# A change to a kernel

A Trainium2 kernel in Tile for eight cores. Each change is traced through the code before it is run; then its result is given, and at the end why.

## The inputs

From the reference program:

~~~python
D_MODEL = 1024
BATCH = 1
SEQ = 1024
DEPTH = 1
D_MIX = D_MODEL
MLA_HEADS = 4
MLA_NOPE = 128
MLA_ROPE = 64
MLA_QK = MLA_NOPE + MLA_ROPE
MLA_V = 128
MLA_Q_LORA = 384
MLA_KV_LORA = 256
DIFF_HEADS = 4
DIFF_DQK = 64
DIFF_DV = 2 * DIFF_DQK
IN_MLA = MLA_Q_LORA + MLA_KV_LORA + MLA_ROPE
IN_DIFF_Q = DIFF_HEADS * 2 * DIFF_DQK
IN_DIFF_V = DIFF_HEADS * DIFF_DV
IN_COLS = IN_MLA + 2 * IN_DIFF_Q + IN_DIFF_V
ROPE_THETA = 10000.0
Q_BLOCK = 128
RMS_EPS = 1e-6
PEER_HEADS = 8
PEER_NKEYS = 128
PEER_EXPERTS = PEER_NKEYS * PEER_NKEYS
PEER_DK_HALF = 128
PEER_TOPK = 16
PEER_CHUNK = 128
ADA_INIT = 0.2
kernel_name = "hybrid_mla_diffattn_peer_adaln"
_drawn_inputs = setup_float32
def setup_float32(seed: int = 0) -> dict:
    key = jax.random.key(0)
    keys = iter(jax.random.split(key, 40))
    def nrm(shape, scale):
        return jax.random.normal(next(keys), shape, jnp.float32) * scale
    def gain(shape):
        return 1.0 + nrm(shape, 0.02)
    L = DEPTH
    return {
        'x': nrm((BATCH, SEQ, D_MODEL), 1.0),
        'c': nrm((BATCH, D_MODEL), 1.0),
        'ada_w': nrm((L, D_MODEL, 6 * D_MODEL), ADA_INIT * D_MODEL ** -0.5),
        'ada_b': nrm((L, 6 * D_MODEL), 0.02),
        'norm1_g': gain((L, D_MODEL)),
        'w_in': nrm((L, D_MODEL, IN_COLS), D_MODEL ** -0.5),
        'mla_q_lat_g': gain((L, MLA_Q_LORA)),
        'mla_w_q_up': nrm((L, MLA_Q_LORA, MLA_HEADS * MLA_QK), MLA_Q_LORA ** -0.5),
        'mla_kv_lat_g': gain((L, MLA_KV_LORA)),
        'mla_w_kv_up': nrm((L, MLA_KV_LORA, MLA_HEADS * (MLA_NOPE + MLA_V)), MLA_KV_LORA ** -0.5),
        'mla_q_g': gain((L, MLA_QK)),
        'mla_k_g': gain((L, MLA_QK)),
        'diff_q_g': gain((L, DIFF_DQK)),
        'diff_k_g': gain((L, DIFF_DQK)),
        'diff_lq1': nrm((L, DIFF_DQK), 0.1),
        'diff_lk1': nrm((L, DIFF_DQK), 0.1),
        'diff_lq2': nrm((L, DIFF_DQK), 0.1),
        'diff_lk2': nrm((L, DIFF_DQK), 0.1),
        'diff_subln_g': gain((L, DIFF_DV)),
        'w_out': nrm((L, D_MIX, D_MODEL), D_MIX ** -0.5),
        'norm2_g': gain((L, D_MODEL)),
        'peer_w_q': nrm((L, D_MODEL, PEER_HEADS * 2 * PEER_DK_HALF), D_MODEL ** -0.5),
        'peer_sub_keys': nrm((L, PEER_HEADS, 2, PEER_NKEYS, PEER_DK_HALF), PEER_DK_HALF ** -0.5),
        'peer_u': nrm((L, PEER_EXPERTS, D_MODEL), D_MODEL ** -0.5),
        'peer_v': nrm((L, PEER_EXPERTS, D_MODEL), PEER_HEADS ** -0.5),
    }
def setup_float32(seed=0):
    import zlib
    import numpy as np
    out = dict(_drawn_inputs(seed))
    spreads = {}
    factors = {'ada_b': 3.459,
     'norm1_g': 8.0,
     'mla_q_lat_g': 8.0,
     'mla_w_q_up': 6.224,
     'mla_kv_lat_g': 8.0,
     'mla_w_kv_up': 3.774,
     'mla_q_g': 8.0,
     'mla_k_g': 8.0,
     'diff_q_g': 8.0,
     'diff_k_g': 8.0,
     'diff_lq1': 64.0,
     'diff_lk1': 8.0,
     'diff_lq2': 8.0,
     'diff_lk2': 4.58,
     'diff_subln_g': 59.139,
     'norm2_g': 8.0,
     'peer_u': 2.927}
    for name, (base, spread) in spreads.items():
        noise = np.random.default_rng([zlib.crc32(name.encode()), seed]).standard_normal(out[name].shape)
        drawn = base * np.exp(spread * noise) if base else spread * noise
        out[name] = __import__('jax').numpy.asarray(drawn.astype(out[name].dtype))
    for name, factor in factors.items():
        out[name] = (out[name] * factor).astype(out[name].dtype)
    return out
def setup_inputs():
    return {k: jnp.asarray(v).astype(jnp.bfloat16) for k, v in setup_float32(0).items()}
~~~

## The kernel

This version passes the check below. Parts that the changes do not touch are left out, as marked.

~~~python
import math
import numpy as np
from concourse import mybir
import concourse.bass as bass
from concourse.masks import make_identity
F32 = mybir.dt.float32
BF = mybir.dt.bfloat16
FH = mybir.dt.float16
I32 = mybir.dt.int32
ALU = mybir.AluOpType
AF = mybir.ActivationFunctionType
AX = mybir.AxisListType
# ... lines 13 to 15 left out
EPS = 1e-6
# ... lines 17 to 22 left out
        "peer_v": (None, ALLC, None),
    }
def rope_np():
    half = 32
# ... lines 27 to 32 stand in the diff
    DI = mybir.DependencyInfo
    SYNC = DI(mybir.DependencyClass.Sync, mybir.DependencyReason.DATA)
    NOSYNC = DI(mybir.DependencyClass.NoSync, mybir.DependencyReason.DATA)
    def after(bi, other, how=SYNC):
# ... lines 37 to 41 left out
            after(bi, chain[-2])
        chain.append(bi)
    def exchange(dst, src, stream=None, **kw):
        with tc.collective(replica_groups=G, shared_outs=[dst], sems=1, stream=stream) as cc:
# ... lines 46 to 51 stand in the diff
        def us(shape, dt=F32):
            return pp.tile(shape, dt, name="us", tag="us", bufs=2)
        def sm(shape, dt=F32):
            return pp.tile(shape, dt, name="sm", tag="sm", bufs=2)
        idF = per.tile([128, 128], F32, name="idF")
        idB = per.tile([128, 128], BF, name="idB")
        idH = per.tile([128, 128], FH, name="idH")
        make_identity(nc, idF[:])
        V.tensor_copy(idB[:], idF[:])
        V.tensor_copy(idH[:], idF[:])
        maskB = per.tile([128, 128], BF, name="maskB")
        PO.memset(maskB[:], 0.0)
        PO.affine_select(out=maskB[:], in_=maskB[:], compare_op=ALU.is_ge, fill=-1.0e30, base=0,
# ... lines 65 to 70 left out
        PO.iota(iotaI[:], [[1, 128]], base=0, channel_multiplier=0)
# ... lines 72 to 74 left out
        PO.memset(mhalf[:], -0.5)
        x2T = per.tile([128, 8, 128], F32, name="x2T")
        h2T = per.tile([128, 2, 8, 64], FH, name="h2T")
        modall = per.tile([128, 8, 6], F32, name="modall")
        prm = per.tile([128, 38], F32, name="prm")
# ... lines 80 to 84 left out
        mu = tc.alloc_tile_pool(name="mu", bufs=1, side="left")
        uT = mu.tile([128, 8, 16, 128], BF, name="uT")
        mg = tc.alloc_tile_pool(name="mg", bufs=1, side="left")
        fr = tc.alloc_tile_pool(name="front", bufs=1, side="right")
        f1 = tc.alloc_tile_pool(name="front1", bufs=1, side="left")
        if True:
            crow = f1.tile([8, 128], BF, name="crow")
# ... lines 92 to 94 left out
            prow = f1.tile([30, 128], BF, name="prow")
            for h in range(3):
                a_ = mg.tile([128, 8, 256], BF, name="ada", tag="ust", bufs=8)
# ... lines 98 to 105 left out
            SY.dma_start(out=prow[29:30, :], in_=ins["mla_k_g"][0:1, 0:128])
            xt = f1.tile([128, 1024], BF, name="xt")
            xo = fr.tile([128, 1024], BF, name="xo")
            pid = PO.partition_id()
# ... lines 110 to 115 stand in the diff
                PO.dma_start(out=gq[:, i, :], in_=src.to_broadcast([128, 64]))
            w_in_v = ins["w_in"][0].rearrange("(b p) n -> p b n", p=128)
            wqu = f1.tile([128, 3, 768], BF, name="wqu")
            wku = f1.tile([128, 2, 1024], BF, name="wku")
# ... lines 120 to 127 left out
            lq = f1.tile([128, 4, 64], BF, name="lq")
            for i, nm in enumerate(("diff_lq1", "diff_lk1", "diff_lq2", "diff_lk2")):
                PO.dma_start(out=lq[:, i, :], in_=ins[nm][0:1, :].to_broadcast([128, 64]))
            for i in range(2):
                PO.dma_start(out=xo[64 * i:64 * i + 64, :], in_=ins["x"][0, bass.ds(pid * 64 + 512 * i, 64), :])
            u_v = ins["peer_u"][0].rearrange("(n p) d -> p n d", p=128)
            w_out_v = ins["w_out"][0].rearrange("(b p) n -> p b n", p=128)
            sk_rows = fr.tile([128, 16, 128], BF, name="sk_rows")
            psc = sm([128, 8], BF)
            PE.transpose(psc[:], crow[:], idB[0:8, 0:8])
            silu = f1.tile([128, 8], FH, name="silu")
            S.activation(silu[:], psc[:], AF.Silu)
            psm = sm([128, 6])
            for b in range(6):
                for k in range(8):
                    PE.matmul(psm[:, b:b + 1], lhsT=ada[b // 2][:, k, (b % 2) * 128:(b % 2) * 128 + 128], rhs=silu[:, k:k + 1],
                              start=(k == 0), stop=(k == 7))
            ps = sm([128, 30], BF)
            PE.transpose(ps[:], prow[:], idB[0:30, 0:30])
            V.tensor_copy(prm[:, 0:30], ps[:])
            adab, n1g, n2g = prm[:, 0:6], prm[:, 6:14], prm[:, 14:22]
            modm = fr.tile([128, 6], F32, name="modm")
# ... lines 150 to 152 left out
            sh1, sc1, g1, sh2, sc2, g2 = [mod[:, 8 * i:8 * i + 8] for i in range(6)]
            st = f1.tile([128, 64], F32, name="st")
            tt = f1.tile([128, 64], F32, name="tt")
            def f4(w, tag):
                shape, dt = [128, w], F32
                return f1.tile(list(shape), dt, name="f4", tag=tag, bufs=1)
# ... lines 159 to 166 stand in the diff
                                op0=ALU.mult, op1=ALU.add)
                for _ in range(2):
                    V.scalar_tensor_tensor(out=t, in0=x, scalar=-0.5, in1=y, op0=ALU.mult, op1=ALU.mult)
                    V.tensor_mul(t, t, y)
                    V.scalar_tensor_tensor(out=y, in0=t, scalar=1.5, in1=y, op0=ALU.add, op1=ALU.mult)
            xh = f1.tile([128, 1024], FH, name="xh")
            S.activation(xh[:], xt[:], AF.Square, scale=1.0 / 32.0, accum_out=st[:, 0:1])
# ... lines 174 to 176 left out
            for b in range(8):
                PE.transpose(psx[b // 4][:, b % 4, :], xh[:, b * 128:(b + 1) * 128], idH[:])
            a1 = f1.tile([128, 8], F32, name="a1")
            V.scalar_tensor_tensor(out=a1[:], in0=sc1, scalar=1.0, in1=n1g, op0=ALU.add, op1=ALU.mult)
            hT = f1.tile([128, 8, 128], FH, name="hT")
            for b in range(4):
                V.tensor_scalar(out=hT[:, b, :], in0=psx[0][:, b, :], scalar1=a1[:, b:b + 1],
                                scalar2=sh1[:, b:b + 1], op0=ALU.mult, op1=ALU.add)
                S.activation(hT[:, 4 + b, :], psx[1][:, b, :], AF.Identity, bias=sh1[:, 4 + b:5 + b],
                             scale=a1[:, 4 + b:5 + b])
            lamt = f1.tile([128, 8], F32, name="lamt")
            jk = f1.tile([128, 704], BF, name="jk")
            for i in range(2):
                V.scalar_tensor_tensor(out=jk[:, 0:64], in0=lq[:, 2 * i, :], scalar=1.0, in1=lq[:, 2 * i + 1, :],
# ... lines 191 to 198 stand in the diff
            scl = (0.125, 1.0, 192.0 ** -0.5, 1.0)
            for i in range(4):
                V.tensor_scalar(out=gs[:, i, :], in0=gq[:, i, :], scalar1=scl[i], scalar2=None, op0=ALU.mult)
            cosb = rope[:, 0:32].unsqueeze(1).to_broadcast([128, 4, 32])
            sinb = rope[:, 32:64].unsqueeze(1).to_broadcast([128, 4, 32])
            V.tensor_mul(Cg[:, :, 0:32], gs[:, :, 0:32], cosb)
            V.tensor_mul(Cg[:, :, 32:64], gs[:, :, 32:64], cosb)
            V.tensor_mul(Sg[:, :, 32:64], gs[:, :, 0:32], sinb)
            V.tensor_mul(Sg[:, :, 0:32], gs[:, :, 32:64], sinb)
            V.tensor_scalar(out=Sg[:, :, 0:32], in0=Sg[:, :, 0:32], scalar1=-1.0, scalar2=None, op0=ALU.mult)
# ... lines 209 to 223 stand in the diff
            ropeo = f1.tile([128, 5, 64], FH, name="ropeo")
            dqk = f1.tile([128, 16, 64], FH, name="dqk")
            pe = f1.tile([128, 5, 64], F32, name="pe")
            def do_rope(out, xin, n, ci, eng):
                m1 = f1.tile([128, 512], F32, name="rm", tag="rm", bufs=4)
                m2 = f1.tile([128, 512], F32, name="rm", tag="rm", bufs=4)
                m1v = m1[:, 0:n * 64].rearrange("p (h d) -> p h d", h=n)
                m2v = m2[:, 0:n * 64].rearrange("p (h d) -> p h d", h=n)
                cb = Cg[:, ci:ci + 1, :].to_broadcast([128, n, 64])
                sa = Sg[:, ci:ci + 1, 0:32].to_broadcast([128, n, 32])
                sb = Sg[:, ci:ci + 1, 32:64].to_broadcast([128, n, 32])
                eng.tensor_mul(m1v, xin, cb)
                eng.tensor_mul(m2v[:, :, 0:32], xin[:, :, 32:64], sa)
# ... lines 237 to 242 left out
            def diff_norm(w, pD, eng):
                sd = f1.tile([128, 512], F32, name="sd", tag="sd", bufs=2)
                S.activation(sd[:], pD[:], AF.Square, scale=1.0 / 8.0)
                a = 32 + 8 * w
                V.tensor_reduce(out=st[:, a:a + 8], in_=sd[:].rearrange("p (h d) -> p h d", h=8), axis=AX.X, op=ALU.add)
                pDv = pD[:].rearrange("p (h d) -> p h d", h=8)
                rsqrt_newton(st[:, a + 16:a + 24], st[:, a:a + 8], tt[:, a:a + 8])
                xd = f1.tile([128, 512], F32, name="xd", tag="sd", bufs=2)
# ... lines 251 to 272 left out
            def fill_u(e, eng):
                if e // 2 not in ut:
                    load_u(e // 2)
                t = ut[e // 2]
                pu = us([128, 8, 128], BF)
                for b in range(8):
                    PE.transpose(pu[:, b, :], t[:, e % 2, b * 128:(b + 1) * 128], idB[:])
                if eng is V:
                    V.tensor_copy(uT[:, :, e, :], pu[:])
                else:
                    S.copy(uT[:, :, e, :], pu[:])
# ... lines 284 to 295 left out
            rcv = fr.tile([128, 8, SL], FH, name="rcv")
            with tc.manual_schedule(engines={ET.PE}):
# ... lines 298 to 347 left out
                V.tensor_tensor(out=kn[:], in0=pKv[:, :, 0:128],
                                in1=st[:, 28:32].unsqueeze(2).to_broadcast([128, 4, 128]), op=ALU.mult)
                S.copy(snd[:, 0:4, 256:384].bitcast(BF), pKv[:, :, 128:256])
# ... lines 351 to 353 left out
                S.copy(snd[:, 4:8, 256:384].bitcast(BF), pV[:].rearrange("p (h d) -> p h d", h=4))
                tr4([qn[:, h, :] for h in range(4)], 0, 0, scale=qkg[:, 0:1])
# ... lines 356 to 359 left out
                for h in range(5):
                    PE.transpose(pr_[:, h, :], ropeo[:, h, :], idH[:])
                V.tensor_copy(snd[0:64, 0:4, 384:512], pr_[:, 0:4, :])
                S.copy(snd[0:64, 0:4, 512:640], pr_[:, 4:5, :].to_broadcast([64, 4, 128]))
                tr4([dqf[:, 4 + h, :] for h in range(4)], 4, 1)
                exchange(rcv[:], snd[:], rearrange="R p S f -> S p R f")
                for e in range(7):
                    fill_u(e, V if e % 2 else S)
                fill_x()
        f1.release()
        gaT = [mg.tile([128, 2, 8, 8, 16], BF, name="ga", tag="ust", bufs=8) for _ in range(8)]
        at = tc.alloc_tile_pool(name="attn", bufs=1, side="right", reuse_waits="tile")
        if True:
            w_out = at.tile([128, 8, 1024], BF, name="w_out")
            for i in range(4):
                bulk(w_out[:, 2 * i:2 * i + 2, :], w_out_v[:, 2 * i:2 * i + 2, :])
# ... lines 376 to 414 stand in the diff
                        o = o_.St[w][:, c0 * 128:c1 * 128]
                        if w == 0:
                            PE.matmul(o, lhsT=q0m[:, qi, :], rhs=rcv[:, c0:c1, 128:256], start=True, stop=False)
                            PE.matmul(o, lhsT=rcv[:, qi, 384:512], rhs=rcv[:, c0:c1, 512:640],
                                      start=False, stop=not last)
                        else:
                            PE.matmul(o, lhsT=q1m[:, qi, :], rhs=rcv[:, c0:c1, 128:256], start=True, stop=not last)
# ... lines 422 to 445 stand in the diff
                    pt = sm([128, 4, 128])
# ... lines 447 to 472 stand in the diff
            def mix(snd2):
                mixT = at.tile([128, 8, 64], BF, name="mixT", tag="mixT", bufs=1)
                exchange(mixT[:], snd2[:], rearrange="R p S f -> S p R f")
                return mixT
            rs = {}
            def res1(h, mixT):
                pX = sm([128, 8, 64])
                for b in range(8):
                    for k in range(8):
                        PE.matmul(pX[:, b, :], lhsT=w_out[:, k, b * 128:(b + 1) * 128], rhs=mixT[:, k, :],
                                  start=(k == 0), stop=(k == 7))
                x2v = x2T[:, :, 64 * h:64 * h + 64]
                t1 = rs["t1"] = at.tile([128, 8, 64], F32, name="t1", tag="t1")
                V.tensor_tensor(out=t1[:], in0=pX[:], in1=bd(g1), op=ALU.mult)
# ... lines 487 to 492 stand in the diff
                pss = sm([128, 64])
# ... lines 494 to 505 stand in the diff
                pu = us([128, 512])
                for k in range(8):
# ... lines 508 to 588 stand in the diff
        fr.release()
        if True:
            lTs = []
            Grs = []
            bk = tc.alloc_tile_pool(name="back", bufs=1, side="right", reuse_waits="tile")
            keys = {}
            def tkA(h):
                qT = bk.tile([128, 16, 64], FH, name="qT", tag="qT", bufs=1)
                pq = big([128, 16, 64])
                for hp in range(16):
                    for k in range(8):
                        PE.matmul(pq[:, hp, :], lhsT=wq[:, k, hp * 128:(hp + 1) * 128], rhs=h2T[:, h, k, :],
                                  start=(k == 0), stop=(k == 7))
                S.copy(qT[:], pq[:])
                keys[h] = qT
            def tkB(h):
                qT = keys[h]
                v16 = bk.tile([128, 8, 16], F32, name="v16", tag="v16")
                pS = big([128, 8, 128])
                for hh in range(2):
                    for j in range(8):
                        hp = 8 * hh + j
                        PE.matmul(pS[64 * hh:64 * hh + 64, j, :], lhsT=qT[:, hp, :], rhs=skT[:, hp, :],
                                  start=True, stop=True)
                key = bk.tile([128, 8, 128], F32, name="key", tag="x2k")
                V.scalar_tensor_tensor(out=key[:].bitcast(I32), in0=pS[:].bitcast(I32),
                                       scalar=-128, in1=iotaI[:].unsqueeze(1).to_broadcast([128, 8, 128]),
# ... lines 616 to 631 left out
                eid = bk.tile([128, 4, 50], I32, name="eid", tag="eid")
                o = 0
                for a0, a1_, nb in ((0, 1, 16), (1, 2, 8), (2, 3, 5), (3, 4, 4), (4, 5, 3), (5, 8, 2), (8, 16, 1)):
                    na = a1_ - a0
                    for t, d, op in ((vv, cand, ALU.add), (ii, eid, ALU.bitwise_or)):
                        if nb == 1:
                            V.tensor_tensor(out=d[:, :, o:o + na], in0=t[:, :, 0, a0:a1_],
                                            in1=t[:, :, 1, 0:1].to_broadcast([128, 4, na]), op=op)
                        else:
                            for i, a in enumerate(range(a0, a1_)):
                                V.tensor_tensor(out=d[:, :, o + nb * i:o + nb * i + nb],
                                                in0=t[:, :, 0, a:a + 1].to_broadcast([128, 4, nb]),
                                                in1=t[:, :, 1, 0:nb], op=op)
                    o += na * nb
                mx = bk.tile([128, 4], F32, name="mx", tag="mx")
                V.tensor_scalar(out=mx[:], in0=cand[:, :, 0], scalar1=2.0 ** -6, scalar2=None, op0=ALU.add)
                pk_ = bk.tile([128, 4, 50], F32, name="pk_", tag="pk_")
                V.tensor_tensor(out=cand[:], in0=cand[:], in1=mx[:].unsqueeze(2).to_broadcast([128, 4, 50]),
                                op=ALU.subtract)
                V.scalar_tensor_tensor(out=pk_[:].bitcast(I32), in0=cand[:].bitcast(I32), scalar=-16384, in1=eid[:],
                                       op0=ALU.bitwise_and, op1=ALU.bitwise_or)
                pick = bk.tile([128, 4, 16], F32, name="pick", tag="pick")
                kt = bk.tile([128, 4, 50], F32, name="kt2", tag="kt")
# ... lines 655 to 660 left out
                pki = pick[:].rearrange("p h k -> p (h k)").bitcast(I32)
                tmpi = bk.tile([128, 3, 64], I32, name="tmpi", tag="tmpi")
                V.tensor_scalar(out=tmpi[:, 0, :], in0=pki, scalar1=16383, scalar2=7, op0=ALU.bitwise_and,
# ... lines 664 to 670 stand in the diff
                tmpi, lst = keys[h]
                pex = bk.tile([128, 4, 16], F32, name="pex", tag="pex")
                S.activation(pex[:], tmpi[:, 2, :].bitcast(F32).rearrange("p (h k) -> p h k", h=4), AF.Exp)
                zz = bk.tile([128, 8], F32, name="zz", tag="zz")
                V.tensor_reduce(out=zz[:, 0:4], in_=pex[:], axis=AX.X, op=ALU.add)
                V.reciprocal(zz[:, 4:8], zz[:, 0:4])
                V.tensor_tensor(out=lst[:, 2, :].rearrange("p (h k) -> p h k", h=4), in0=pex[:],
                                in1=zz[:, 4:8].unsqueeze(2).to_broadcast([128, 4, 16]), op=ALU.mult)
                keys[h] = lst
            def tkC(h):
                lst = keys[h]
                plt = sm([128, 3, 64])
                for i in range(3):
                    for hh in range(2):
                        r_ = slice(64 * hh, 64 * hh + 64)
                        PE.transpose(plt[r_, i, :], lst[r_, i, :], idF[r_, r_])
                lT = bk.tile([128, 3, 64], BF, name="lT", tag="lT", bufs=2)
# ... lines 688 to 691 left out
            iotaT = bk.tile([128, 128, 8], BF, name="iotaT")
            V.tensor_copy(iotaT[:], iotaB[:].unsqueeze(2).to_broadcast([128, 128, 8]))
            def gD(h, g):
                lT = lTs[h]
                Ah = bk.tile([128, 128, 8], BF, name="Ah", tag="Ah", bufs=2)
                Bh = bk.tile([128, 128, 8], BF, name="Bh", tag="Bh", bufs=2)
                def row(i):
                    return lT[:, i:i + 1, 8 * g:8 * g + 8].to_broadcast([128, 128, 8])
# ... lines 700 to 703 left out
            def gP(h, g):
                if g % 2 == 0:
                    cur["Gs"] = bk.tile([128, 8, 16, 16], BF, name="Gs", tag="Gs", bufs=2)
# ... lines 707 to 709 left out
                for c in range(2):
                    pg = sm([128, 4, 128])
                    for q in range(4):
                        PE.matmul(pg[:, q, :], lhsT=Bh[:, :, 4 * c + q], rhs=Ah[:, :, 4 * c + q], start=True, stop=True)
                    o = 8 * (g % 2) + 4 * c
                    S.copy(Gsv[:, o:o + 4, :], pg[:])
                if g % 2 == 1:
                    Gr = bk.tile([128, 8, 256], BF, name="Gr", tag="Gr", bufs=4)
                    exchange(Gr[:], Gs[:].rearrange("p s i t -> p s (i t)"), stream="g", rearrange="R p S f -> S p R f")
# ... lines 719 to 736 stand in the diff
                vS = per.tile([128, 16, 1024], BF, name="vS", tag="A")
                v_v = ins["peer_v"][0].rearrange("(n p) d -> p n d", p=128)
                for i in range(8):
# ... lines 740 to 743 left out
            def vpre(p):
                Gv = Grs[p][:].rearrange("p r (e t) -> p e r t", e=16)
                for i in range(8):
                    gap = gaT[i][:, :, p, :, :]
                    V.tensor_tensor(out=gap, in0=gap, in1=Gv[:, 2 * i:2 * i + 2, :, :], op=ALU.mult)
                py = big([128, 1024])
                ys = bk.tile([128, 1024], BF, name="ys", tag="ys", bufs=2)
                yr = bk.tile([16, 1024], BF, name="yr", tag="yr", bufs=2)
                vt[p] = py, ys, yr
            def vmm(p, hf, e0, e1):
                py = vt[p][0]
                for e in range(e0, e1):
                    PE.matmul(py[:, hf * 512:(hf + 1) * 512], lhsT=gaT[e // 2][:, e % 2, p, :, :],
                              rhs=vS_[0][:, e, hf * 512:(hf + 1) * 512], start=(e == 0), stop=(e == 15))
            def vys(p, hf):
                py, ys, _ = vt[p]
                V.tensor_tensor(out=ys[:, hf * 512:(hf + 1) * 512], in0=py[:, hf * 512:(hf + 1) * 512],
                                in1=g2f[:, hf * 512:(hf + 1) * 512], op=ALU.mult)
            def vrs(p, c0, wid):
                _, ys, yr = vt[p]
                ysv, yrv = ys[:, c0:c0 + wid], yr[:, c0:c0 + wid]
                with tc.collective(replica_groups=G, shared_outs=[yrv], shared_ins=[ysv], sems=1, stream="rs") as cc:
                    inc = cc.remote_dma_broadcast_einops(yrv, ysv, remote_sem=cc.sems[0],
                                                         reduce="R (S q) f -> S q f", op=ALU.add)
                    cc.wait_inc(cc.sems[0], inc, acquire=[yrv], acquire_for_writing=[ysv])
            def vfin(p, c0, wid):
                yr = vt[p][2]
                yrv = yr[:, c0:c0 + wid]
                if c0 == 0:
                    x2r = bk.tile([16, 1024], F32, name="x2r", tag="x2r", bufs=1)
                    oa = bk.tile([16, 8, 1024], BF, name="oa", tag="oa", bufs=1)
                    vt[p] += (x2r, oa)
                    SY.dma_start(out=x2r[:], in_=cur["x2k"][16 * p:16 * p + 16, :])
                x2r, oa = vt[p][3:]
                V.tensor_add(yrv, yrv, x2r[:, c0:c0 + wid])
                oav = oa[:]
                if wid == 512:
                    oav = oa[:].rearrange("q r f -> q (r f)")[:, 8 * c0:8 * c0 + 4096].rearrange("q (r f) -> q r f", r=8)
                exchange(oav, yrv, stream="ag", repeat="R p f -> S p R f")
                SY.dma_start(out=out_v[p // 4, p % 4][:, :, c0:c0 + wid], in_=oav)
            with tc.manual_schedule(engines={ET.PE, ET.DVE, ET.Activation}):
                tkA(0)
                u_tile(0, 7, GE)
                tkB(0)
# ... lines 788 to 794 stand in the diff
                tkC(0)
                gD(0, 0)
                u_tile(0, 13, GE)
                for g in range(8):
                    gP(0, g)
                    if g < 7:
                        gD(0, g + 1)
# ... lines 802 to 823 stand in the diff
                        if gn < 8 and (p or hf):
                            gP(1, gn)
# ... lines 826 to 832 stand in the diff
                        if p == 7:
                            vrs(p, 512 * hf, 512)
                        if hf == 0 and p > 0:
# ... lines 836 to 840 left out
        bk.release()
        mg.release()
        mu.release()
~~~

## The check

Each version is built for the chip and then run in the instruction-level simulator with its race detector on. The run must end, and the outputs must be finite and agree with the reference within bounds. A version can fail by a data race, a semaphore race, a deadlock, NaN or inf, wrong values, a read of memory that it has not written, or a refusal by the build. The simulator fills memory that was never written with NaN and refuses most reads of bytes that still belong to an earlier tile. Tile gives a tile its slot at its first write; tiles of one tag take their slots in the order in which the code first writes them, while other ready work may be reordered; a deadlock over slots is found when the kernel is built. The race detector takes semaphore waits and drains, with what follows from them, as order. Queue order serves between TensorE's matmuls and transposes, except in the row-tile case below; on another engine it does not order a compute instruction's write after an earlier compute instruction's read, whatever the distance. It also counts as data races, when nothing orders them, two engines on one PSUM bank and 32-partition quadrant, reads included; two matmuls from different row tiles of one tiling mode into one bank and quadrant; and two Pool instructions in which different Q7 cores both read or both write the same 16 partitions, the cores being counted from each operand's start partition. A wait on an engine's compute instruction covers its earlier compute instructions. Most reads of SBUF or PSUM bytes last written under another tensor's name are refused, padding included.

## Change 1, to the kernel above

~~~diff
--- before.py
+++ after.py
@@ -27,6 +27,14 @@
     inv = 1.0 / (np.float32(10000.0) ** (np.arange(half, dtype=np.float32) / np.float32(half)))
     ang = np.arange(1024, dtype=np.float32)[:, None] * inv[None, :].astype(np.float32)
     return np.ascontiguousarray(np.concatenate([np.cos(ang), np.sin(ang)], axis=1).astype(np.float32))
+def flag_np():
+    f = np.zeros((8, 128, 4), np.float32)
+    f[0:4, :, 0] = 1.0
+    f[0:4, :, 2:4] = 1.0
+    f[4:8, 0:64, 0] = 1.0
+    f[4:8, :, 1] = 1.0
+    f[4:8, 64:128, 3] = 1.0
+    return np.ascontiguousarray(f.reshape(1024, 4))
 def kernel(tc, ins, outs):
     nc = tc.nc
     V, S, PO, PE, SY = nc.vector, nc.scalar, nc.gpsimd, nc.tensor, nc.sync
@@ -46,6 +54,7 @@
             inc = cc.remote_dma_broadcast_einops(dst, src, remote_sem=cc.sems[0], **kw)
             cc.wait_inc(cc.sems[0], inc, acquire=[dst])
     rope_d = nc.inline_tensor(rope_np(), name="rope_tab")
+    flag_d = nc.inline_tensor(flag_np(), name="flag_tab")
     with tc.sbuf_pool(name="per", bufs=1) as per, tc.psum_pool(name="psum", bufs=1) as pp:
         def big(shape, dt=F32):
             return pp.tile(shape, dt, name="big", tag="big", bufs=2)
@@ -110,6 +119,8 @@
             PO.dma_start(out=xt[:], in_=ins["x"][0, bass.ds(pid * 128, 128), :])
             rope = f1.tile([128, 64], F32, name="rope")
             PO.dma_start(out=rope[:], in_=rope_d[bass.ds(pid * 128, 128), :])
+            flg = fr.tile([128, 8], F32, name="flg")
+            PO.dma_start(out=flg[:, 0:4], in_=flag_d[bass.ds(pid * 128, 128), :])
             gq = f1.tile([128, 4, 64], BF, name="gq")
             for i, src in enumerate((ins["diff_q_g"][0:1, :], ins["diff_k_g"][0:1, :],
                                      ins["mla_q_g"][0:1, 128:192], ins["mla_k_g"][0:1, 128:192])):
@@ -159,8 +170,8 @@
             def rsqrt_pool(y, x):
                 PO.tensor_scalar(out=x, in0=x, scalar1=EPS, scalar2=None, op0=ALU.add)
                 PO.tensor_tensor(out=y, in0=x, in1=mhalf[:, 0:x.shape[-1]], op=ALU.pow)
-            def rsqrt_newton(y, x, t):
-                V.tensor_scalar(out=x, in0=x, scalar1=EPS, scalar2=None, op0=ALU.add)
+            def rsqrt_newton(y, x, t, src=None):
+                V.tensor_scalar(out=x, in0=x if src is None else src, scalar1=EPS, scalar2=None, op0=ALU.add)
                 V.tensor_scalar(out=t.bitcast(I32), in0=x.bitcast(I32), scalar1=1, scalar2=None,
                                 op0=ALU.logical_shift_right)
                 V.tensor_scalar(out=y.bitcast(I32), in0=t.bitcast(I32), scalar1=-1.0, scalar2=float(0x5F3759DF),
@@ -191,8 +202,13 @@
                                        op0=ALU.mult, op1=ALU.mult, accum_out=lamt[:, i:i + 1])
             S.activation(lamt[:, 2:4], lamt[:, 0:2], AF.Exp)
             V.tensor_sub(lamt[:, 4:5], lamt[:, 2:3], lamt[:, 3:4])
-            nlam = fr.tile([128, 1], F32, name="nlam")
+            nlam = f1.tile([128, 1], F32, name="nlam")
             V.tensor_scalar(out=nlam[:], in0=lamt[:, 4:5], scalar1=-1.0, scalar2=-0.2, op0=ALU.mult, op1=ALU.add)
+            V.tensor_mul(flg[:, 4:5], flg[:, 1:2], nlam[:])
+            V.scalar_tensor_tensor(out=flg[:, 5:6], in0=prm[:, 27:28], scalar=0.8, in1=flg[:, 1:2], op0=ALU.mult, op1=ALU.mult)
+            V.tensor_add(flg[:, 5:6], flg[:, 5:6], flg[:, 2:3])
+            a2 = fr.tile([128, 8], F32, name="a2")
+            V.scalar_tensor_tensor(out=a2[:], in0=sc2, scalar=1.0, in1=n2g, op0=ALU.add, op1=ALU.mult)
             Cg = f1.tile([128, 4, 64], F32, name="Cg")
             Sg = f1.tile([128, 4, 64], F32, name="Sg")
             gs = f1.tile([128, 4, 64], F32, name="gs")
@@ -209,15 +225,10 @@
             qkg = f1.tile([128, 1], F32, name="qkg")
             V.scalar_tensor_tensor(out=qkg[:], in0=prm[:, 28:29], scalar=192.0 ** -0.5, in1=prm[:, 29:30],
                                    op0=ALU.mult, op1=ALU.mult)
-            SL = 5 * 128 + 4
+            SL = 5 * 128
             snd = f1.tile([128, 8, SL], FH, name="snd")
-            V.memset(snd[:, :, 384:SL], 0.0)
-            PO.memset(snd[:, 0:4, 640:641], 1.0)
-            PO.memset(snd[0:64, 4:8, 640:641], 1.0)
-            PO.memset(snd[:, 4:8, 641:642], 1.0)
-            PO.memset(snd[:, 0:4, 642:643], 1.0)
-            V.tensor_scalar(out=snd[:, 4:8, 642:643], in0=prm[:, 27:28].unsqueeze(1).to_broadcast([128, 4, 1]),
-                            scalar1=0.8, scalar2=None, op0=ALU.mult)
+            PO.memset(snd[64:128, 0:4, 384:SL], 0.0)
+            PO.memset(snd[:, 4:8, 384:SL], 0.0)
             def proj(dst, lo, hi):
                 for k in range(8):
                     PE.matmul(dst, lhsT=hT[:, k, :], rhs=wA[:, k, lo:hi], start=(k == 0), stop=(k == 7))
@@ -376,39 +387,32 @@
             bulk(sk_rows[:], ins["peer_sub_keys"][0].rearrange("h s (a k) d -> (h s a) k d", k=16))
             wq = per.tile([128, 8, 2048], BF, name="wq", tag="A")
             wq_v = ins["peer_w_q"][0].rearrange("(b p) n -> p b n", p=128)
-            flg = fr.tile([128, 8], F32, name="flg")
-            V.tensor_copy(flg[:, 0:3], rcv[:, 0, 640:643])
-            rowm, fdiff, gcol = flg[:, 0:1], flg[:, 1:2], flg[:, 2:3]
-            V.tensor_mul(flg[:, 3:4], fdiff, nlam[:])
-            nlamh = flg[:, 3:4]
-            V.tensor_scalar(out=flg[:, 4:5], in0=fdiff, scalar1=-1.0, scalar2=1.0, op0=ALU.mult, op1=ALU.add)
-            V.tensor_scalar(out=flg[:, 5:6], in0=rowm, scalar1=-1.0, scalar2=1.0, op0=ALU.mult, op1=ALU.add)
-            V.tensor_scalar(out=flg[:, 5:6], in0=flg[:, 5:6], scalar1=fdiff, scalar2=flg[:, 4:5], op0=ALU.mult, op1=ALU.add)
+            rowm, fdiff, fmla, row2 = [flg[:, i:i + 1] for i in range(4)]
+            nlamh, gcol = flg[:, 4:5], flg[:, 5:6]
             q0m = at.tile([128, 8, 128], FH, name="q0m")
             q1m = at.tile([128, 8, 128], FH, name="q1m")
-            V.tensor_scalar(out=q0m[:], in0=rcv[:, :, 0:128], scalar1=rowm, scalar2=None, op0=ALU.mult)
-            V.tensor_scalar(out=q1m[:], in0=rcv[:, :, 0:128], scalar1=flg[:, 5:6], scalar2=None, op0=ALU.mult)
-            a2 = fr.tile([128, 8], F32, name="a2")
-            V.scalar_tensor_tensor(out=a2[:], in0=sc2, scalar=1.0, in1=n2g, op0=ALU.add, op1=ALU.mult)
-            last_exp = [None]
-            mid = at.tile([128, 4, 16], F32, name="mid")
+            def qmask(lo):
+                V.tensor_scalar(out=q0m[:, lo:lo + 4, :], in0=rcv[:, lo:lo + 4, 0:128], scalar1=rowm, scalar2=None,
+                                op0=ALU.mult)
+                S.mul(q1m[:, lo:lo + 4, :], rcv[:, lo:lo + 4, 0:128], row2)
             def bd(ap, w=64):
                 return ap.unsqueeze(2).to_broadcast([128, 8, w])
             class Tile_:
                 pass
-            def s1S(qi):
-                o_ = Tile_()
-                o_.qi, nk = qi, qi + 1
-                n = o_.n = nk * 128
-                o_.sg = at.tile([128, 16], F32, name="sg", tag="sg", bufs=3)
-                o_.St = []
-                if n <= 512:
-                    bt = big([128, 2, 512])
-                    o_.St = [bt[:, w, 0:n] for w in range(2)]
-                    o_.bt = bt
-                else:
-                    o_.St = [big([128, 1024])[:, 0:n] for w in range(2)]
-                for w in range(2):
+            def S_(qi, ws=(0, 1), o_=None):
+                nk = qi + 1
+                n = nk * 128
+                if o_ is None:
+                    o_ = Tile_()
+                    o_.qi, o_.n = qi, n
+                    o_.sg = at.tile([128, 16], F32, name="sg", tag="sg", bufs=4)
+                    o_.St = [None, None]
+                    if n <= 512:
+                        o_.bt = big([128, 2, 512])
+                        o_.St = [o_.bt[:, w, 0:n] for w in range(2)]
+                for w in ws:
+                    if n > 512:
+                        o_.St[w] = big([128, 1024])[:, 0:n]
                     for c0 in range(0, nk, 4):
                         c1 = min(c0 + 4, nk)
                         last = c1 == nk
@@ -422,24 +426,27 @@
                         if last:
                             PE.matmul(o_.St[w][:, qi * 128:n], lhsT=idB[:], rhs=maskB[:], start=False, stop=True)
                 return o_
-            def s1M(o_, ws=(0, 1)):
+            def M_(o_, w=None):
                 sa, n = o_.sg, o_.n
+                if w is None:
+                    V.tensor_reduce(out=sa[:, 0:2], in_=o_.bt[:, :, 0:n], axis=AX.X, op=ALU.max, negate=True)
+                else:
+                    V.tensor_reduce(out=sa[:, w:w + 1], in_=o_.St[w], axis=AX.X, op=ALU.max, negate=True)
+            def E_(o_, ws=(0, 1)):
                 if ws[0] == 0:
                     o_.P = at.tile([128, 2, 1024], BF, name="P", tag="P", bufs=2)
-                if n <= 512:
-                    V.tensor_reduce(out=sa[:, 0:2], in_=o_.bt[:, :, 0:n], axis=AX.X, op=ALU.max, negate=True)
                 for w in ws:
-                    if n > 512:
-                        V.tensor_reduce(out=sa[:, w:w + 1], in_=o_.St[w], axis=AX.X, op=ALU.max, negate=True)
-                    last_exp[0] = S.activation(o_.P[:, w, 0:n], o_.St[w], AF.Exp, bias=sa[:, w:w + 1],
-                                               accum_out=sa[:, 2 + w:3 + w])
-            def s2a(o_):
-                sa, nk = o_.sg, o_.qi + 1
+                    S.activation(o_.P[:, w, 0:o_.n], o_.St[w], AF.Exp, bias=o_.sg[:, w:w + 1],
+                                 accum_out=o_.sg[:, 2 + w:3 + w])
+            def D_(o_):
+                sa = o_.sg
                 V.reciprocal(sa[:, 4:6], sa[:, 2:4])
                 V.scalar_tensor_tensor(out=sa[:, 6:7], in0=sa[:, 2:3], scalar=nlamh, in1=sa[:, 5:6],
                                        op0=ALU.mult, op1=ALU.mult)
-                dg = at.tile([128, 128], BF, name="dg", tag="dg", bufs=2)
-                V.tensor_scalar(out=dg[:], in0=idB[:], scalar1=sa[:, 6:7], scalar2=None, op0=ALU.mult)
+                o_.dg = at.tile([128, 128], BF, name="dg", tag="dg", bufs=2)
+                V.tensor_scalar(out=o_.dg[:], in0=idB[:], scalar1=sa[:, 6:7], scalar2=None, op0=ALU.mult)
+            def PT_(o_):
+                nk = o_.qi + 1
                 o_.PT = at.tile([128, 8, 128], BF, name="PT", tag="PT", bufs=2)
                 for c0 in range(0, nk, 4):
                     c1 = min(c0 + 4, nk)
@@ -447,26 +454,27 @@
                     for kb in range(c0, c1):
                         PE.matmul(pt[:, kb - c0, :], lhsT=o_.P[:, 0, kb * 128:(kb + 1) * 128], rhs=idB[:],
                                   start=True, stop=False)
-                        PE.matmul(pt[:, kb - c0, :], lhsT=o_.P[:, 1, kb * 128:(kb + 1) * 128], rhs=dg[:],
+                        PE.matmul(pt[:, kb - c0, :], lhsT=o_.P[:, 1, kb * 128:(kb + 1) * 128], rhs=o_.dg[:],
                                   start=False, stop=True)
                     S.copy(o_.PT[:, c0:c1, :], pt[:, 0:c1 - c0, :])
-            def s2b(o_):
+            def V_(o_):
                 sa, nk = o_.sg, o_.qi + 1
                 po = sm([128, 128])
                 for kb in range(nk):
                     PE.matmul(po[:], lhsT=o_.PT[:, kb, :], rhs=rcv[:, kb, 256:384].bitcast(BF),
                               start=(kb == 0), stop=(kb == nk - 1))
-                of = at.tile([128, 128], F32, name="of", tag="of", bufs=2)
-                V.tensor_scalar(out=of[:], in0=po[:], scalar1=sa[:, 4:5], scalar2=None, op0=ALU.mult)
-                S.activation(po[:], of[:], AF.Square, scale=128.0 ** -0.5, accum_out=sa[:, 8:9])
+                o_.of = at.tile([128, 128], F32, name="of", tag="of", bufs=3)
+                V.tensor_scalar(out=o_.of[:], in0=po[:], scalar1=sa[:, 4:5], scalar2=None, op0=ALU.mult)
+                S.activation(po[:], o_.of[:], AF.Square, scale=128.0 ** -0.5, accum_out=sa[:, 8:9])
                 rsqrt_pool(sa[:, 9:10], sa[:, 8:9])
-                V.tensor_scalar(out=sa[:, 10:11], in0=sa[:, 9:10], scalar1=fdiff, scalar2=flg[:, 4:5], op0=ALU.mult,
+            def R_(o_, snd2):
+                sa = o_.sg
+                V.tensor_scalar(out=sa[:, 10:11], in0=sa[:, 9:10], scalar1=fdiff, scalar2=fmla, op0=ALU.mult,
                                 op1=ALU.add)
-                o_.ob = at.tile([128, 128], BF, name="ob", tag="ob", bufs=2)
-                V.tensor_scalar(out=o_.ob[:], in0=of[:], scalar1=sa[:, 10:11], scalar2=None, op0=ALU.mult)
-            def s2c(o_, snd2):
+                ob = at.tile([128, 128], BF, name="ob", tag="ob", bufs=2)
+                V.tensor_scalar(out=ob[:], in0=o_.of[:], scalar1=sa[:, 10:11], scalar2=None, op0=ALU.mult)
                 pot = sm([128, 128], BF)
-                PE.transpose(pot[:], o_.ob[:], idB[:])
+                PE.transpose(pot[:], ob[:], idB[:])
                 a = 2 * (o_.qi % 4)
                 V.tensor_scalar(out=snd2[:, a:a + 2, :].rearrange("p s t -> p (s t)"), in0=pot[:], scalar1=gcol,
                                 scalar2=None, op0=ALU.mult)
@@ -487,6 +495,7 @@
                 V.tensor_tensor(out=x2v, in0=t1[:], in1=xT[:, :, 64 * h:64 * h + 64], op=ALU.add)
                 sqb = rs["sqb"] = at.tile([128, 8, 64], BF, name="sqb", tag="sqb")
                 S.activation(sqb[:], x2v, AF.Square)
+                V.tensor_tensor(out=t1[:], in0=x2v, in1=bd(a2[:]), op=ALU.mult)
             def res2(h):
                 x2v = x2T[:, :, 64 * h:64 * h + 64]
                 sqb, t1 = rs["sqb"], rs["t1"]
@@ -494,12 +503,10 @@
                 for b in range(8):
                     PE.matmul(pss[:], lhsT=onesB[:], rhs=sqb[:, b, :], start=(b == 0), stop=(b == 7))
                 nw = at.tile([128, 3, 64], F32, name="nw", tag="nw")
-                V.tensor_copy(nw[:, 0, :], pss[:])
-                rsqrt_newton(nw[:, 1, :], nw[:, 0, :], nw[:, 2, :])
+                rsqrt_newton(nw[:, 1, :], nw[:, 0, :], nw[:, 2, :], pss[:])
                 t2 = at.tile([128, 8, 64], F32, name="t2", tag="t2")
-                V.tensor_tensor(out=t2[:], in0=x2v, in1=nw[:, 1:2, :].to_broadcast([128, 8, 64]), op=ALU.mult)
-                V.tensor_tensor(out=t1[:], in0=t2[:], in1=bd(a2[:]), op=ALU.mult)
-                V.tensor_tensor(out=h2T[:, h], in0=t1[:], in1=bd(sh2), op=ALU.add)
+                V.tensor_tensor(out=t2[:], in0=t1[:], in1=nw[:, 1:2, :].to_broadcast([128, 8, 64]), op=ALU.mult)
+                V.tensor_tensor(out=h2T[:, h], in0=t2[:], in1=bd(sh2), op=ALU.add)
                 exchange(h2x[h][:], h2T[:, h].rearrange("p b t -> p (b t)"), repeat="R p f -> S p R f")
             def u_tile(hf, e, fn):
                 h2v = h2x[hf][:].rearrange("p r (b t) -> p r b t", b=8)
@@ -508,81 +515,101 @@
                     PE.matmul(pu[:], lhsT=uT[:, k, e, :], rhs=h2v[:, :, k, :], start=(k == 0), stop=(k == 7))
                 src = pu[:].rearrange("q (r p t) -> q r p t", r=8, p=4)
                 S.activation(gaT[e // 2][:, e % 2, 4 * hf:4 * hf + 4, :, :].rearrange("q p r t -> q r p t"), src, fn)
-            def gelu_fix(e0, e1):
-                for i in range(e0 // 2, e1 // 2):
-                    gv = gaT[i][:, :, 0:4, :, :].rearrange("q e p r t -> q e (p r t)")
-                    S.activation(gv, gv, AF.Gelu)
+            def gelu_fix(e):
+                gv = gaT[e // 2][:, e % 2, 0:4, :, :].rearrange("q p r t -> q (p r t)")
+                S.activation(gv, gv, AF.Gelu)
             ID = AF.Identity
             with tc.manual_schedule(engines={ET.PE, ET.DVE, ET.Activation}):
                 snA = at.tile([128, 8, 64], BF, name="snd2", tag="snd2", bufs=2)
                 snB = at.tile([128, 8, 64], BF, name="snd2", tag="snd2", bufs=2)
-                t3 = s1S(3)
-                t2_ = s1S(2)
-                s1M(t3)
-                s2a(t3)
-                s1M(t2_)
-                fill_u(7, V)
-                t1_ = s1S(1)
-                s2b(t3)
-                s2a(t2_)
-                s1M(t1_)
-                fill_u(8, S)
-                t0_ = s1S(0)
-                s2c(t3, snA)
-                s2b(t2_)
-                s2a(t1_)
-                s1M(t0_)
-                s2c(t2_, snA)
-                s2b(t1_)
-                s2a(t0_)
-                s2c(t1_, snA)
-                s2b(t0_)
-                t7 = s1S(7)
-                s2c(t0_, snA)
+                qmask(0)
+                o3 = S_(3)
+                o2 = S_(2)
+                M_(o3)
+                E_(o3)
+                M_(o2)
+                E_(o2)
+                D_(o3)
+                PT_(o3)
+                o1 = S_(1)
+                M_(o1)
+                E_(o1)
+                V_(o3)
+                D_(o2)
+                PT_(o2)
+                o0 = S_(0)
+                M_(o0)
+                E_(o0)
+                V_(o2)
+                R_(o3, snA)
+                D_(o1)
+                PT_(o1)
+                qmask(4)
+                o7 = S_(7, (0,))
+                V_(o1)
+                D_(o0)
+                PT_(o0)
+                R_(o2, snA)
+                S_(7, (1,), o7)
+                V_(o0)
+                R_(o1, snA)
+                M_(o7, 0)
+                E_(o7, (0,))
+                R_(o0, snA)
                 mA = mix(snA)
-                s1M(t7)
-                fill_u(9, S)
-                fill_u(10, V)
-                fill_u(11, S)
-                s2a(t7)
+                M_(o7, 1)
+                E_(o7, (1,))
+                o6 = S_(6, (0,))
+                for e in range(7, 10):
+                    fill_u(e, V if e % 2 else S)
+                D_(o7)
+                PT_(o7)
+                M_(o6, 0)
+                E_(o6, (0,))
+                S_(6, (1,), o6)
                 res1(0, mA)
-                t6 = s1S(6)
-                s1M(t6, (0,))
+                M_(o6, 1)
+                E_(o6, (1,))
+                V_(o7)
                 res2(0)
-                s1M(t6, (1,))
-                fill_u(12, S)
-                s2b(t7)
-                fill_u(13, V)
-                s2a(t6)
-                s2c(t7, snB)
-                fill_u(14, S)
-                t5 = s1S(5)
-                s2b(t6)
-                fill_u(15, V)
-                s1M(t5)
-                s2c(t6, snB)
+                D_(o6)
+                PT_(o6)
+                R_(o7, snB)
+                for e in range(10, 13):
+                    fill_u(e, V if e % 2 else S)
+                o5 = S_(5)
+                M_(o5, 0)
+                M_(o5, 1)
+                E_(o5)
+                V_(o6)
+                for e in range(13, 16):
+                    fill_u(e, V if e % 2 else S)
+                D_(o5)
+                PT_(o5)
+                R_(o6, snB)
+                o4 = S_(4)
+                M_(o4, 0)
+                M_(o4, 1)
+                E_(o4)
                 u_tile(0, 0, ID)
-                s2a(t5)
-                t4 = s1S(4)
-                u_tile(0, 1, ID)
-                s1M(t4)
-                s2b(t5)
-                u_tile(0, 2, ID)
-                s2a(t4)
-                s2c(t5, snB)
-                u_tile(0, 3, ID)
-                s2b(t4)
-                u_tile(0, 4, ID)
-                s2c(t4, snB)
+                V_(o5)
+                D_(o4)
+                PT_(o4)
+                R_(o5, snB)
+                u_tile(0, 1, AF.Gelu)
+                V_(o4)
+                u_tile(0, 2, AF.Gelu)
+                R_(o4, snB)
                 mB = mix(snB)
-                u_tile(0, 5, ID)
-                gelu_fix(0, 4)
+                u_tile(0, 3, AF.Gelu)
+                gelu_fix(0)
                 fill_sk(0)
                 fill_sk(1)
+                u_tile(0, 4, AF.Gelu)
                 res1(1, mB)
+                u_tile(0, 5, AF.Gelu)
+                res2(1)
                 u_tile(0, 6, AF.Gelu)
-                res2(1)
-                gelu_fix(4, 6)
         for h in range(8):
             bulk(wq[:, h, :], wq_v[:, h, :])
         at.release()
@@ -664,7 +691,7 @@
                                 op1=ALU.logical_shift_right)
                 V.tensor_scalar(out=tmpi[:, 1, :], in0=pki, scalar1=127, scalar2=None, op0=ALU.bitwise_and)
                 V.tensor_scalar(out=tmpi[:, 2, :], in0=pki, scalar1=-16384, scalar2=None, op0=ALU.bitwise_and)
-                lst = bk.tile([128, 3, 64], F32, name="lst", tag="lst")
+                lst = bk.tile([128, 3, 64], F32, name="lst", tag="eid")
                 V.tensor_copy(lst[:, 0:2, :], tmpi[:, 0:2, :])
                 keys[h] = (tmpi, lst)
             def tkB2(h):
@@ -719,18 +746,19 @@
                     Grs.append(Gr)
             g2b = bk.tile([128, 8, 128], F32, name="g2b")
             g2f = g2b[:].rearrange("p b d -> p (b d)")
-            def prep_out():
+            def prep_g2():
                 pg2 = big([128, 8, 128])
                 for b in range(8):
-                    dgm = bk.tile([128, 128], F32, name="dgm", tag="dgm", bufs=1)
-                    V.tensor_scalar(out=dgm[:], in0=idF[:], scalar1=g2[:, b:b + 1], scalar2=None, op0=ALU.mult)
+                    dgm = bk.tile([128, 128], F32, name="dgm", tag="dgm", bufs=2)
+                    S.mul(dgm[:], idF[:], g2[:, b:b + 1])
                     PE.matmul(pg2[:, b, :], lhsT=onesF[:], rhs=dgm[:], start=True, stop=True)
-                V.tensor_copy(g2b[:], pg2[:])
+                S.copy(g2b[:], pg2[:])
+            def prep_x2():
                 x2p = big([128, 8, 128])
                 for b in range(8):
                     PE.transpose(x2p[:, b, :], x2T[:, b, :], idF[:])
                 x2k = cur["x2k"] = bk.tile([128, 1024], F32, name="x2k", tag="x2k")
-                S.copy(x2k[:], x2p[:].rearrange("p b d -> p (b d)"))
+                V.tensor_copy(x2k[:], x2p[:].rearrange("p b d -> p (b d)"))
             GE = AF.Gelu
             vS_ = []
             def load_v():
@@ -788,7 +816,9 @@
                 u_tile(0, 8, GE)
                 tkA(1)
                 load_v()
-                for e in range(9, 12):
+                u_tile(0, 9, GE)
+                prep_g2()
+                for e in range(10, 12):
                     u_tile(0, e, GE)
                 tkB2(0)
                 u_tile(0, 12, GE)
@@ -802,22 +832,22 @@
                     k = 14 + g
                     u_tile(k // 16, k % 16, GE)
                 tkB(1)
-                for e in range(6, 11):
+                for e in range(6, 12):
                     u_tile(1, e, GE)
                 tkB2(1)
-                prep_out()
-                u_tile(1, 11, GE)
+                u_tile(1, 12, GE)
                 tkC(1)
                 gD(1, 0)
-                u_tile(1, 12, GE)
-                for g in range(3):
+                u_tile(1, 13, GE)
+                prep_x2()
+                for g in range(2):
                     gP(1, g)
                     gD(1, g + 1)
-                    u_tile(1, 13 + g, GE)
+                    u_tile(1, 14 + g, GE)
                 vpre(0)
-                gn = 3
+                gn = 2
                 for p in range(8):
-                    if p < 4 and p < 7:
+                    if p < 7 and p != 3:
                         vpre(p + 1)
                     for hf in range(2):
                         vmm(p, hf, 0, 8)
@@ -826,7 +856,7 @@
                             gn += 1
                             if gn < 8:
                                 gD(1, gn)
-                        if hf == 0 and 4 <= p < 7:
+                        if hf == 0 and p == 3:
                             vpre(p + 1)
                         vmm(p, hf, 8, 16)
                         vys(p, hf)
~~~

### Trace

1. Hunks in order.
   - `flag_np` and `flag_d`: a [1024,4] constant, loaded into `flg[:, 0:4]` (pool `fr`).
   - `rsqrt_newton`: gains `src`.
   - `nlam` moves to `f1`; `flg` columns 4 and 5 and `a2` are computed early.
   - `snd`/`rcv`: SL goes from 644 to 640; one DVE memset and four Pool memsets become two Pool memsets, one starting at partition 64.
   - Attention: `s1S/s1M/s2a/s2b/s2c` become `S_/M_/E_/D_/PT_/V_/R_`; `sg` gets 4 bufs, `of` 3, `mid` goes.
   - `res1/res2` reordered; `gelu_fix` is per expert.
   - `lst` takes tag `eid`; `prep_out` is split; `dgm` gets 2 bufs; the back schedule and the `vpre` placement change.

2. Flag values. Old `rowm` was 1 for slots 0–3, and 1 on partitions 0–63 of slots 4–7. `f[0:4,:,0]` and `f[4:8,0:64,0]` match. Old column 5 was (1-rowm)*fdiff+(1-fdiff): 1 for cores 0–3, 1 on 64–127 for cores 4–7. `f[0:4,:,2:4]` and `f[4:8,64:128,3]` give that. `gcol` = 0.8*prm27*fdiff + fmla: 1 or 0.8*gain, as before. `nlamh` = fdiff*nlam. Values agree, and the DMA writes columns 0–3 before the DVE reads them.

3. Lifetimes. `nlam` is read only into `flg[:, 4:5]`, before `f1.release()`. `flg` and `a2` sit in `fr`, released after the attention block. `sg` +64 B, `of` +512 B, `mid` −256 B, `rcv` −64 B: small growth.

4. Is every byte of `snd` written? Slots 0–3, columns 384–639: partitions 64–127 by the first memset; 0–63 by `V.tensor_copy(snd[0:64, 0:4, 384:512], ...)` and `S.copy(snd[0:64, 0:4, 512:640], ...)`. Slots 4–7, 384–639: the second memset. Columns 0–383 are written as before, partly in left-out `tr4`. `rcv[:, 0, 640:643]` is no longer read. Coverage holds.

5. Do the two Pool memsets conflict? `PO.memset(snd[64:128, 0:4, 384:SL], 0.0)` starts at partition 64. With cores counted from the operand's start, cores 0–3 write partitions 64–127. `PO.memset(snd[:, 4:8, 384:SL], 0.0)` starts at 0, so cores 4–7 write 64–127. On partitions 64–79 core 0 writes in one and core 4 in the other. Bytes are disjoint: per-partition elements 384–2559 against 2944–5119. The check's rule names the same 16 partitions, and includes two reads, so it does not turn on common bytes.

6. Does anything order them? Disjoint regions create no RAW, WAR or WAW edge, so no printed line calls for a wait between them. The Trainium skill's GPSIMD page states that consecutive Pool instructions are no barrier between cores: a core begins N+1 as soon as its own share of N is done. The removed Pool memsets all started at partition 0, so each block kept one core. Left-out Pool work could stand between the two, but a full-height Pool write there would meet the same mismatch. The suspicion stays open as a finding, subject to any wait the builder may add by itself.

7. `big`, two slots. o3:A, o2:B, o1:A after `E_(o3)`, o0:B after `E_(o2)`, o7w0:A after `E_(o1)`, o7w1:B after `E_(o0)`, o6w0:A after `E_(o7, (0,))`, o6w1:B after `E_(o7, (1,))`, o5 after both o6 exps, o4 after `E_(o5)`. Each release is earlier in program order.

8. Other tags. P: `E_(o1)` follows `PT_(o3)`; `E_(o5)` follows `PT_(o7)`. PT: `PT_(o1)` follows `V_(o3)`; `PT_(o4)` follows `V_(o6)`. `of`: three slots, and `R_(o3)` precedes `V_(o1)`. `sg`: o7's first write is `M_(o7, 0)`, after `R_(o3)`; o4's follows `R_(o0)`. No slot cycle.

9. Operands. `S.mul(q1m..., row2)` and `S.mul(dgm[:], idF[:], g2[:, b:b + 1])` give a [128,1] pointer scale, which the ScalarE page allows an ACTIVATE. `rsqrt_newton(..., pss[:])` is one PSUM input on DVE. `fdiff`/`fmla` are both fp32 pointers.

10. `res1/res2`: t1 becomes x2*a2, then times rsqrt, plus sh2; algebra unchanged, and the rewrite of `t1` follows its read into `x2v`. Experts: hf 0 gets 0–6 in attention, then 7–15; hf 1 gets 0–5, 6–11, 12, 13, 14, 15. Only expert 0 uses ID, and `gelu_fix(0)` covers it.

11. `lst` on `eid`: `eid`'s last printed read makes `pk_`, before `lst` is written; `tkB(1)` writes `eid` after `tkC(0)` read `lst`. `x2k` shares with `key`, and `prep_x2` follows `tkB(1)`. `g2b` is written before `vys`.

12. Tail. gn starts at 2: p=0 hf=1 gives gP 2; p=1 gives 3 and 4; p=2 gives 5 and 6; p=3 hf=0 gives 7. `vpre(4)` needs `Grs[4]`, from `gP(1, 1)`; `vpre(5)` at p=4 needs gP 3; `vpre(7)` needs gP 7. All exist. Gr's fifth tile needs `vpre(0)`, which waits on nothing later.

13. Weighing. Values, slots and lifetimes close. What remains is the pair of unordered Pool memsets with different cores writing partitions 64–127, which would be reported in the front phase, before anything later. The forecast is a data race; doubt lies in whether the build orders Pool instructions with shifted start partitions by itself.

Verdict before the run: it fails with a data race (chance of passing: 40 in 100).

### Result

The version passed the check.

## Why change 1 passed

A near version was refused by the build:

~~~text
ValueError: Not enough space for pool "back" with 80.15625 kb per partition, max_allocated=0 in MemoryType.SB. There was 79.6875 kb per partition left
Pool allocated at kernel.py:689
~~~

From that version to this one:

~~~diff
--- before.py
+++ after.py
@@ -692,5 +692,5 @@
                 V.tensor_scalar(out=tmpi[:, 1, :], in0=pki, scalar1=127, scalar2=None, op0=ALU.bitwise_and)
                 V.tensor_scalar(out=tmpi[:, 2, :], in0=pki, scalar1=-16384, scalar2=None, op0=ALU.bitwise_and)
-                lst = bk.tile([128, 3, 64], F32, name="lst", tag="lst")
+                lst = bk.tile([128, 3, 64], F32, name="lst", tag="eid")
                 V.tensor_copy(lst[:, 0:2, :], tmpi[:, 0:2, :])
                 keys[h] = (tmpi, lst)
~~~

The change could most easily have broken on space in pool `back`. `dgm` goes from `bufs=1` to `bufs=2`; a [128,128] F32 tile is 512 B per partition. The near version kept `lst` under its own tag and was refused: 80.15625 kb wanted, 79.6875 kb left, 480 B short.

The only differing line is `lst = bk.tile([128, 3, 64], F32, name="lst", tag="eid")`. `lst` is 768 B and `eid`, [128,4,50] I32, is 800 B. Tiles of one tag share a slot of the largest size, so the 768 B go and the `eid` slot does not grow. The pool becomes 79.40625 kb, 288 B under the limit. Set against the passing kernel, `back` shrinks by 256 B net. The limit comes from the message, the slot rule from the language of the code.

The sharing also keeps values right. The last printed read of `eid` forms `pk_`, before `V.tensor_copy(lst[:, 0:2, :], ...)`. `tkC(0)` reads the first `lst` before `tkB(1)` writes `eid` again.

The simulator reported no race on the two Pool memsets of `snd`. The check's rule counts such a pair by partitions and not by bytes, so the pass points to a wait between them; no printed line shows that wait.

On a chip. No chip run of this version is shown, and a pass in the simulator leaves that open.

The trace in hindsight. Step 6 went wrong. It moved from disjoint regions to "no printed line calls for a wait between them", and step 13 ranked that as a reported race. It assumed, without a printed line, that no wait stands between `PO.memset(snd[64:128, 0:4, 384:SL], 0.0)` and `PO.memset(snd[:, 4:8, 384:SL], 0.0)`. Step 5's core count is right, and so is its reading that the rule names partitions and not common bytes. Step 6 itself named left-out Pool work and a wait that the builder may add; with the order of the two memsets not visible, lower confidence was due.

No step added up `back`. Step 3 closed space after the front and attention pools only, and step 11 treated `tag="eid"` as a lifetime question. The printed shapes give +512 B for `dgm` and −768 B for `lst`, a net fall, which closes the space risk in `back` before any run.

To carry over. When a change adds a buffer to one tag and moves another tile onto a shared tag in the same pool, add up both in bytes against the passing pool, then, if the shared tag has one slot, check that the two sharers are never live together.
